# A change to a kernel

A Trainium2 kernel in Tile. Each change is traced through the code before it is run; then its result is given, and at the end why.

## The inputs

From the reference program:

~~~python
D_MODEL = 1024
BATCH = 1
SEQ = 1024
DEPTH = 1
GLA_HEADS = 4
GLA_DK = D_MODEL // (2 * GLA_HEADS)
GLA_DV = D_MODEL // GLA_HEADS
GLA_RANK = 16
GLA_TAU = 16.0
GLA_CHUNK = 64
MLSTM_HEADS = 4
MLSTM_INNER = D_MODEL
MLSTM_DH = MLSTM_INNER // MLSTM_HEADS
MLSTM_CONV = 4
MLSTM_BLOCK = 4
MLSTM_NBLK = MLSTM_INNER // MLSTM_BLOCK
MLSTM_CHUNK = 64
FOX_HEADS = 8
FOX_DH = D_MODEL // FOX_HEADS
FOX_QBLOCK = 128
N_BRANCH = 3
D_FF = ((8 * D_MODEL // 3 + 255) // 256) * 256
FFN_CONV = 3
EPS = 1e-6
IN_SPLITS = (
    GLA_HEADS * GLA_DK, GLA_HEADS * GLA_DK, GLA_HEADS * GLA_DV, GLA_RANK, GLA_HEADS * GLA_DV,
    MLSTM_INNER, MLSTM_INNER,
    FOX_HEADS * FOX_DH, FOX_HEADS * FOX_DH, FOX_HEADS * FOX_DH, FOX_HEADS, FOX_HEADS * FOX_DH,
    N_BRANCH * D_MODEL,
)
N_IN = sum(IN_SPLITS)
kernel_name = 'hybrid_gla_mlstm_fox_convffn'
_first_inputs = setup_inputs
_narrow_inputs = setup_inputs
~~~

The reference program's inputs, by name, type and shape:

~~~text
x: float32 [1, 1024, 1024]
norm_mix: float32 [1, 1024]
w_in: float32 [1, 1024, 12312]
b_gate: float32 [1, 3, 1024]
gla_w_lr: float32 [1, 16, 512]
gla_b_lr: float32 [1, 512]
gla_norm: float32 [1, 1024]
mlstm_conv_w: float32 [1, 4, 1024]
mlstm_conv_b: float32 [1, 1024]
mlstm_wq: float32 [1, 256, 4, 4]
mlstm_wk: float32 [1, 256, 4, 4]
mlstm_wv: float32 [1, 256, 4, 4]
mlstm_w_i: float32 [1, 3072, 4]
mlstm_b_i: float32 [1, 4]
mlstm_w_f: float32 [1, 3072, 4]
mlstm_b_f: float32 [1, 4]
mlstm_skip: float32 [1, 1024]
mlstm_norm: float32 [1, 1024]
fox_b_f: float32 [1, 8]
w_branch: float32 [1, 3, 1024, 1024]
w_out: float32 [1, 1024, 1024]
norm_ffn: float32 [1, 1024]
ffn_w_up: float32 [1, 1024, 5632]
ffn_conv_w: float32 [1, 3, 5632]
ffn_conv_b: float32 [1, 5632]
ffn_w_down: float32 [1, 2816, 1024]
norm_final: float32 [1024]
~~~

## The kernel

This version passes the check below. Parts that the changes do not touch are left out, as marked.

~~~python
from contextlib import ExitStack
import concourse.bass as bass
import concourse.tile as tile
from concourse import mybir
F32 = mybir.dt.float32
F32R = mybir.dt.float32r
BF16 = mybir.dt.bfloat16
I32 = mybir.dt.int32
AF = mybir.ActivationFunctionType
ALU = mybir.AluOpType
PSUM = bass.MemoryType.PSUM
P = 128
T = 1024
D = 1024
KT = 8
NFF = 22
EPS = 1e-6
BIG = 1e30
COLS = {}
_n = 0
for _name, _count in (
    ("nm", 8), ("nf", 8), ("bg", 24), ("blr", 4), ("gn", 8), ("cw", 32), ("cb", 8),
    ("sk", 8), ("mn", 8), ("fw", 132), ("fb", 44), ("gb", 1), ("fxb", 1),
):
    COLS[_name] = _n
# ... lines 26 to 38 stand in the diff
        self.src, self.xc, self.post, self.name, self.nk = (src1, src2), xc, post, name, nk
        self.done, self.wide, self.acc, self.load = done, wide, acc, load
# ... lines 41 to 66 stand in the diff
            yield prev, 3
        yield j, 6
        if prev is not None:
            yield prev, 4
# ... lines 71 to 78 stand in the diff
            yield j, p
class Kern:
    def __init__(self, ctx, tc, a):
        self.ctx, self.tc, self.nc, self.a = ctx, tc, tc.nc, a
        self.written = set()
        self.const = ctx.enter_context(tc.tile_pool(name="const", bufs=1))
        self.dram = ctx.enter_context(tc.tile_pool(name="dram", bufs=1, space=bass.MemoryType.DRAM))
        self.psa = ctx.enter_context(tc.tile_pool(name="psa", bufs=4, space=PSUM))
        self.psg = ctx.enter_context(tc.tile_pool(name="psg", bufs=4, space=PSUM))
        self.big = ctx.enter_context(tc.tile_pool(name="big", bufs=1, reuse_waits="tile"))
        self.swp = ctx.enter_context(tc.tile_pool(name="swp", bufs=1, reuse_waits="tile"))
        self.raw2 = self.sums = None
    def setup(self):
        c, nc, a = self.const, self.nc, self.a
        cst = c.tile([P, 3, P], F32, name="cst")
        nc.sync.dma_start(out=cst, in_=a["consts"][:, 1:4, :])
        self.mposT, self.mneg, self.m01T = (cst[:, i, :] for i in range(3))
# ... lines 96 to 109 left out
        else:
            self.y_d = self.dram.tile([3, KT, P, T], F32, name="y_d")
        self.g_d = self.dram.tile([24, P, T], F32, name="g_d")
        for n, c in (("z_d", 8), ("gq_d", 4), ("gk_d", 4), ("r_d", 8), ("fq_d", 8), ("fk_d", 8), ("fo_d", 8),
                     ("xc_d", 8), ("gv_d", 8), ("fv_d", 8)):
            setattr(self, n, self.dram.tile([c, P, T], F32, name=n))
# ... lines 116 to 118 left out
        self.f_d = self.dram.tile([NFF, P, T], F32, name="f_d")
        self.glr_d = self.dram.tile([16, T], F32, name="glr_d")
        self.nf_d = self.dram.tile([8, T], F32, name="nf_d")
# ... lines 122 to 126 left out
    def group(self, g, dt, name):
        return self.big.tile([P, 4, 2, 512] if dt is F32R else [P, 4, T], dt, tag=f"g{g}", name=name)
# ... lines 129 to 145 left out
    def stream(self, xc):
# ... lines 147 to 156 left out
        yield from gla(0, 0)
        yield from gla(1, 0)
        self.xms = {}
        for h in range(4):
            def dst(m, h=h):
                if 2 * h + m not in self.xms:
                    self.xms[2 * h + m] = self.mp.tile([P, T], F32, tag="xm", name="xm", bufs=3)
# ... lines 164 to 170 left out
        for h in range(4):
            if h > 1:
                yield from gla(h, 0)
            yield from gla(h, 1)
# ... lines 175 to 184 left out
    def norm(self, x, pool, vec):
        nc = self.nc
        junk = pool.tile([P, D], BF16, tag="xs", name="junk", bufs=4)
# ... lines 188 to 199 left out
    def turn4(self, xs, k):
        ps = self.pa()
        for i, x in enumerate(xs):
            self.tr(ps[:, i * P:(i + 1) * P], x[:, k * P:(k + 1) * P])
        return ps
    def blocks0(self, xs, pool, gain):
        nc = self.nc
        b = {}
        for n, k in enumerate((0, 4, 1, 5, 2, 6, 3, 7)):
            ps = self.turn4(xs, k)
# ... lines 210 to 216 left out
    def put(self, xc, n, i, src, base, eng=None):
        if n not in xc:
            xc[n] = {}
            xc["t", n] = self.group(base[n], F32R, f"x{n}")
        t = xc["t", n][:, i, :, :]
        self.split(src, t[:, 0, :], t[:, 1, :], eng)
        xc[n][i] = (t[:, 0, :], t[:, 1, :])
    def blocks1(self, xs, b, pool, gain, xc, base, qtile, ttile):
        nc = self.nc
        t1, b22 = [], []
        for i in range(4):
            ps = self.turn4(xs, i)
            t = ttile(i)
            nc.vector.scalar_tensor_tensor(out=t, in0=ps, scalar=self.col(gain, i), in1=b[i],
                                           op0=ALU.mult, op1=ALU.subtract)
            t1.append(t)
            self.put(xc, 5, i, t, base)
        yield
        for i in range(4):
            ps = self.turn4(xs, 4 + i)
            q = qtile(i)
            nc.scalar.activation(q, ps, AF.Copy, scale=self.col(gain, 4 + i))
            b22.append(q)
            nc.vector.tensor_tensor(out=t1[i], in0=q, in1=t1[i], op=ALU.subtract)
# ... lines 241 to 251 stand in the diff
            self.put(xc, 4, i, b[4 + i], base)
        yield
    def start(self, pool, xc, stream):
        xs = []
        def load(tt):
            x = pool.tile([P, D], F32, tag="x", name="x", bufs=4)
            self.nc.sync.dma_start(out=x, in_=self.a["x"][tt * P:(tt + 1) * P, :])
            return x
        xs = [load(0)]
        self.ident = self.const.tile([P, P], F32, name="ident")
        self.nc.sync.dma_start(out=self.ident, in_=self.a["consts"][:, 0, :])
        xs += [load(tt) for tt in range(1, 4)]
        self.setup()
        xs = [self.norm(x, pool, i % 2) for i, x in enumerate(xs)]
        b = self.blocks0(xs, pool, "nm")
        xs = [load(tt) for tt in range(4, 8)]
# ... lines 268 to 282 stand in the diff
        wm = pool.tile([P, 8, 40], F32, name="wm")
        nc.sync.dma_start(out=wm, in_=self.a["w_misc"])
        wh = pool.tile([P, 8, 40], F32R, name="wmh")
        wl = pool.tile([P, 8, 40], F32R, name="wml")
        self.split(wm, wh, wl)
        glr = pool.tile([16, T], F32, name="glr")
        z = pool.tile([8, T], F32, name="fxz")
        e = pool.tile([8, T], F32, name="fxe")
        for hf in range(2):
            sl = slice(512 * hf, 512 * hf + 512)
            parts = [(n, 4 * kh) for n, kh in (((1, 0), (2, 1)), ((1, 0), (5, 0), (3, 1)))[hf]]
            ps = self.pa()
            for m, (n, k0) in enumerate(parts):
                for i in range(4):
                    xh, xl = xc[n][i]
                    k = k0 + i
                    first, last = m == 0 and i == 0, m == len(parts) - 1 and i == 3
                    self.mm(ps[0:40, :], wh[:, k, :], xh, first, False)
                    self.mm(ps[0:40, :], wh[:, k, :], xl, False, False)
                    self.mm(ps[0:40, :], wl[:, k, :], xh, False, last)
# ... lines 303 to 307 left out
        nc.vector.tensor_tensor_scan(e, self.ones[0:8, 0:1].broadcast_to([8, T]), z, 0.0,
# ... lines 309 to 317 left out
    def mx_post(self, mp, gx, pre):
# ... lines 319 to 337 left out
        for h in range(4):
# ... lines 339 to 345 left out
            for jj in range(2):
                j = 2 * h + jj
                while ("mx", j) not in self.written:
                    yield
                xm = self.xms.pop(j)
# ... lines 351 to 353 left out
                acc = mp.tile([P, T], F32, tag="acc", name="acc", bufs=2)
                nc.vector.tensor_scalar(acc, xm, self.col("cw", 24 + j), self.col("cb", j),
                                        op0=ALU.mult, op1=ALU.add)
                for tap in range(3):
                    s = 3 - tap
                    nc.vector.scalar_tensor_tensor(
                        out=acc[:, s:], in0=xm[:, :T - s], scalar=self.col("cw", 8 * tap + j),
# ... lines 361 to 376 left out
                for hf in (1, 0):
# ... lines 378 to 387 left out
                    halves.append((ah, al))
                nc.sync.dma_start(out=self.xc_d[j], in_=acc)
                yield
                for hf, (ah, al) in zip((1, 0), halves):
                    for w in range(2):
                        ps = self.pa()
                        for n, (b, x) in enumerate(((bh, ah), (bh, al), (bl, ah))):
# ... lines 395 to 404 left out
                    for n, (w, x) in enumerate(((uh, ah), (uh, al), (ul, ah))):
# ... lines 406 to 408 left out
    def mgate(self, mp, gx, pre, rcols, decb, mw_d):
# ... lines 410 to 468 left out
        for i, x in enumerate((am, em, wa)):
# ... lines 470 to 475 left out
    def mlstm(self, pool, rcols, decb, mw_d):
        nc, a = self.nc, self.a
        N = 32
        qks, vas, mbs, qss, Pms, kws, nums = ({} for _ in range(7))
        state = [None]
        def split2(src, name, bufs, eng=None):
            hi = pool.tile(list(src.shape), F32R, tag=f"{name}h", name=f"{name}h", bufs=bufs)
            lo = pool.tile(list(src.shape), F32R, tag=f"{name}l", name=f"{name}l", bufs=bufs)
# ... lines 484 to 506 left out
        def local(g):
            h, c = divmod(g, 8)
            qk = qks.pop(g)
# ... lines 510 to 523 left out
            nc.vector.scalar_tensor_tensor(out=Pm, in0=ps[:, 0:P], scalar=1.0 / 16.0, in1=mbs.pop(g)[:, 0, :],
                                           op0=ALU.mult, op1=ALU.mult)
            Pms[g] = split2(Pm, "Pm", 2)
        def carry(g):
            h, c = divmod(g, 8)
            vh, vl = vas.pop(g)
            Ph, Pl = Pms.pop(g)
            pi = self.pa()
            terms = []
            if c:
                C, Ch, Cl = state[0]
                qh, ql = qss.pop(g)
# ... lines 536 to 538 left out
            for n, (w, x) in enumerate(terms):
                self.mm(pi[:, 0:258], w, x, n == 0, n == len(terms) - 1)
            if c < 7:
                kh, kl = kws.pop(g)
# ... lines 543 to 559 left out
        def finish(hh):
            h, hf = divmod(hh, 2)
            num = nums.pop(hh)
# ... lines 563 to 599 left out
        for s in range(N + 2):
# ... lines 601 to 607 left out
            if 0 <= s - 2 < N:
                carry(s - 2)
                if (s - 2) % 4 == 3:
                    side.append(finish((s - 2) // 4))
# ... lines 612 to 615 left out
        while side:
            self.tick(side)
            yield
    def tick(self, side):
        for g in list(side):
            if next(g, self) is self:
# ... lines 622 to 624 left out
    def gla(self, pool):
# ... lines 626 to 631 left out
        halves, vs, os_, kms, qxs, kss, kts, ats = ({} for _ in range(8))
        S = pool.tile([P, 256], F32, name="S")
        state = [None]
        def split2(src, name, bufs, eng=None):
            hi = pool.tile(list(src.shape), F32R, tag=f"{name}h", name=f"{name}h", bufs=bufs)
            lo = pool.tile(list(src.shape), F32R, tag=f"{name}l", name=f"{name}l", bufs=bufs)
# ... lines 638 to 675 left out
        def values(hh):
            h, q = divmod(hh, 2)
            vs[hh] = [[pool.tile([P, 2, 256], F32R, tag=f"v{w}", name=f"v{w}", bufs=3) for w in "hl"] for _ in range(2)]
            for i in range(2):
# ... lines 680 to 688 left out
                for n, (vh, vl) in enumerate(vs[hh]):
                    self.split(ps[:, 2 * n:2 * n + 2, :], vh[:, :, sl], vl[:, :, sl])
        def prep(g):
            qi, ki, dec, _ = halves[g // 4]
            c = g % 4
            t0 = slice(c * P, c * P + 64)
            t1 = slice(c * P + 64, (c + 1) * P)
            kms[g] = km = pool.tile([P, P], F32, tag="km", name="km", bufs=2)
            nc.gpsimd.tensor_scalar(km[:, 0:64], ki[:, t0], dec[:, c, 0:1], None, op0=ALU.mult)
            nc.gpsimd.tensor_copy(out=km[:, 64:128], in_=ki[:, t1])
            if g % 8:
                qx = pool.tile([P, P], F32, tag="qx", name="qx", bufs=2)
                nc.gpsimd.tensor_copy(out=qx[:, 0:64], in_=qi[:, t0])
                nc.gpsimd.tensor_scalar(qx[:, 64:128], qi[:, t1], dec[:, c, 0:1], None, op0=ALU.mult)
# ... lines 703 to 706 left out
        def local(g):
            qi, ki, dec, _ = halves[g // 4]
# ... lines 709 to 711 left out
            self.mm(ps[:, 64:128], kms.pop(g), qi[:, c * P + 64:(c + 1) * P], True, True)
            nc.vector.copy_predicated(out=att[g % 2], mask=m01, data=ps[:, 0:128])
            ats[g] = split2(att[g % 2], "att", 2, nc.gpsimd)
            if g % 8 < 7:
                pt = self.pa()[:, 0:P]
                self.tr(pt, kss.pop(g))
                kts[g] = split2(pt, "kt", 2)
        def carry(g):
# ... lines 720 to 723 left out
            ah, al = ats.pop(g)
            terms = [(ah, vh), (ah, vl), (al, vh)]
            if c:
                qh, ql = qxs.pop(g)
                Sh, Sl = state[0]
                terms += [(qh, Sh), (ql, Sh), (qh, Sl)]
            for n, (w, x) in enumerate(terms):
                self.mm(po, w, x, n == 0, n == len(terms) - 1)
            if c < 7:
                pu = self.pa()[:, 0:256]
                kh, kl = kts.pop(g)
                for n, (w, x) in enumerate(((kh, vh), (kh, vl), (kl, vh))):
                    self.mm(pu, w, x, n == 0, n == 2)
                if c == 0:
                    nc.vector.tensor_copy(out=S, in_=pu)
                else:
                    nc.vector.scalar_tensor_tensor(out=S, in0=S, scalar=d12[:, c % 4:c % 4 + 1], in1=pu,
                                                   op0=ALU.mult, op1=ALU.add)
                state[0] = split2(S, "S", 1)
            o = pool.tile([P, 256], F32, tag="o", name="o", bufs=6)
            os_.setdefault(g // 4, []).append(o)
            nc.scalar.copy(out=o, in_=po)
        def finish(hh):
            h, hf = divmod(hh, 2)
            o = os_.pop(hh)
# ... lines 749 to 771 left out
        for _ in prologue(0):
            self.tick(side)
            yield
        while side:
            self.tick(side)
            yield
        for s in range(N + 2):
            if s < N:
                while s // 4 not in halves:
# ... lines 781 to 787 left out
            if 0 <= s - 2 < N:
                g = s - 2
                carry(g)
                if g % 4 == 3:
                    side.append(finish(g // 4))
                if g % 4 == 0 and g // 4 < 7:
                    side.append(values(g // 4 + 1))
            if s % 4 == PRO and s // 4 < 7:
                side.append(prologue(s // 4 + 1))
            self.tick(side)
            yield
        while side:
            self.tick(side)
            yield
    def fox(self, pool):
        nc = self.nc
        sc = float(128 ** -0.5)
        heads, vals, qs_, ogs, Ls, pts, pvs = ({} for _ in range(7))
        def load_k(h):
            self.need(("fk", h))
            nf = pool.tile([P, T], F32, tag="nf", name="nf")
            nc.sync.dma_start(out=nf, in_=self.nf_d[h, :].partition_broadcast(P))
            kh = pool.tile([P, T], F32R, tag="kh", name="kh")
            kl = pool.tile([P, T], F32R, tag="kl", name="kl")
# ... lines 812 to 816 left out
            heads[h] = (nf, kh, kl)
        def load_v(h):
            self.need(("fv", h))
            xs = []
            for q in range(2):
                x = pool.tile([P, 512], F32, tag="fin", name="fv", bufs=1)
                nc.sync.dma_start(out=x, in_=self.fv_d[h][:, 512 * q:512 * q + 512])
                xs.append(x)
# ... lines 825 to 827 left out
            for q, x in enumerate(xs):
# ... lines 829 to 835 left out
        def load_q(u):
# ... lines 837 to 842 left out
            nc.scalar.activation(qh, x, AF.Copy, scale=sc)
            nc.vector.scalar_tensor_tensor(out=ql, in0=x, scalar=sc, in1=qh.bitcast(F32),
                                           op0=ALU.mult, op1=ALU.subtract)
            qs_[u] = (qh, ql)
        def probs(u, g):
            h, p = u
            tb = 2 * p + g
            nf, kh, kl = heads[h]
# ... lines 851 to 855 left out
            nc.gpsimd.tensor_tensor(out=nfm, in0=nf[:, ts_], in1=self.mneg, op=ALU.add)
# ... lines 857 to 859 left out
            last = -3.0e38
            ns = 0
            for s0 in range(0, n, 512):
# ... lines 863 to 870 left out
                if e0 > s0:
                    parts.append((slice(s0, e0), nf[:, s0:e0]))
                if s0 <= tb * P < s1:
                    parts.append((ts_, nfm))
                for dst, add in parts:
                    nc.vector.tensor_tensor_reduce(
                        out=L[:, dst], in0=pl[:, dst.start - s0:dst.stop - s0], in1=add, scale=1.0,
                        scalar=last, op0=ALU.add, op1=ALU.max, accum_out=sm[:, ns:ns + 1])
                    last = sm[:, ns:ns + 1]
                    ns += 1
            w = (tb + 1) * P
            nc.vector.tensor_scalar(sm[:, 4:5], last, -1.0, None, op0=ALU.mult)
# ... lines 883 to 904 left out
        def mix(u, c):
            h, p = u
            vh, vl = vals[h]
            hi, lo = pts.pop((u, c))
# ... lines 909 to 929 left out
        side.append(load_v(0))
# ... lines 931 to 936 left out
        for n, u in enumerate(units):
# ... lines 938 to 940 left out
            steps = max(p + 2, 3)
            for i in range(steps):
                if p == 3 and h < 7:
                    if i == 0:
                        load_k(h + 1)
                    if i == 3:
                        side.append(load_v(h + 1))
                if i <= p:
                    turn(u, i)
                j = i - (steps - p - 1)
                if 0 <= j <= p:
                    mix(u, j)
# ... lines 953 to 958 left out
    def combos(self, n, block, xc, base, order, ytile, ttile, engs):
# ... lines 960 to 966 left out
        for p in order:
            for i in range(n):
# ... lines 969 to 978 left out
                    engs[p].tensor_tensor(out=src, in0=src, in1=b, op=ALU.subtract)
                elif p == 6:
                    b = load(1, i, 1)
                    src = ts[i]
                    engs[p].tensor_tensor(out=src, in0=b, in1=src, op=ALU.subtract)
                elif p == 7:
                    src = load(0, i, 0)
                    engs[p].tensor_tensor(out=src, in0=ts[i], in1=src, op=ALU.subtract)
                else:
                    src = load(1, i, 0)
                    engs[p].tensor_tensor(out=src, in0=src, in1=ts[i], op=ALU.subtract)
                due.append((p, i, src))
                if len(due) > LAG:
                    q, m, t = due.pop(0)
                    self.put(xc, q, m, t, base)
                yield
# ... lines 995 to 1001 stand in the diff
            pool, mg = env["late"], env["mg"]
            j = 2 * p + m
            sl = slice(512 * (1 - hf), 512 * (1 - hf) + 512)
            th = pool.tile([P, 512], F32, tag="gth", name="gth", bufs=2)
            nc.sync.dma_start(out=th, in_=self.g_d[8 * b + j][:, sl])
            if y is not None:
                t = x if (m, hf) == (1, 1) else y
                nc.vector.tensor_tensor(out=t, in0=x, in1=y, op=ALU.add)
                x = t
            o = mg[j // 4][:, j % 4, sl]
            nc.vector.scalar_tensor_tensor(out=th if n else o, in0=th, scalar=1.0, in1=x, op0=ALU.add, op1=ALU.mult)
            if n:
                nc.gpsimd.tensor_tensor(out=o, in0=o, in1=th, op=ALU.add)
        def kept(nm):
            return env["late"].tile([P, 512], F32, tag="s5", name=nm, bufs=4) if nm == "s5" else None
        return Job(a["w_br"][8 * b + 2 * p], a["w_br"][8 * b + 2 * p + 1], xc, post, "br", wide=True, kept=kept)
    def out_job(self, env, p, xc, rows, done):
        nc = self.nc
        def load(job):
            mg = env["mg"]
            for i in range(2):
                rows[2 * p + i] = r = self.raw_tile(job, "x2")
                nc.sync.dma_start(out=r, in_=self.a["x"][(2 * p + i) * P:(2 * p + i + 1) * P, :])
            return [mg[kh][:, :, (2 * p + i) * P:(2 * p + i + 1) * P] for i in range(2) for kh in range(2)]
        def acc(m, hf, b):
            o = rows[2 * p + m][:, 512 * hf:512 * hf + 512]
            nc.vector.scalar_tensor_tensor(out=o, in0=b, scalar=0.5, in1=o, op0=ALU.mult, op1=ALU.add)
        return Job(None, None, xc, None, "wo", wide=True, acc=acc, load=load, done=lambda: done(p))
    def wsplit(self, a, nm):
        hi = self.swp.tile([P, 512], F32R, tag="sh", name=f"{nm}h", bufs=4)
        lo = self.swp.tile([P, 512], F32R, tag="sl", name=f"{nm}l", bufs=4)
        self.split(a, self.like(hi, a), self.like(lo, a))
        return hi, lo
    def like(self, t, a):
# ... lines 1036 to 1044 stand in the diff
            self.mm(bank, wh[:, ks], xh, start and k == 0, False, True)
            self.mm(bank, wh[:, ks], xl, False, False, True)
            self.mm(bank, wl[:, ks], xh, False, k == n - 1, True)
    def raw_tile(self, job, name):
        if job.second:
            return self.raw2.tile([P, T], F32, tag="raw2", name=name, bufs=4)
        return self.swp.tile([P, T], F32, tag="raw", name=name, bufs=4)
    def load_w(self, job):
        if job.load is not None:
            job.raw = job.load(job)
            return
        H = P * job.nk
        raw = []
        for src in job.src:
            r = self.raw_tile(job, f"{job.name}_raw")
            self.nc.sync.dma_start(out=r[:, 0:2 * H] if len(src.shape) == 2 else
                                   r[:, 0:2 * H].rearrange("p (j t) -> p j t", t=P), in_=src)
            raw.append(r)
        job.raw = [raw[i][:, H * k:H * k + H] for i in range(2) for k in range(2)]
    def prep(self, job, p):
        a11, a12, a21, a22 = job.raw
        def comb(t, a, b, op, nm):
            if t is None:
                if job.held is not None:
                    t = job.held.tile([P, 512], F32, tag="S", name=nm, bufs=4)
                else:
                    t = self.swp.tile([P, 512], F32, tag="ws", name=nm, bufs=3)
                t = self.like(t, a11)
            self.nc.gpsimd.tensor_tensor(out=t, in0=a, in1=b, op=op)
            return t
        place = job.sum1 if job.inplace and p != 5 else None
        if p == 1:
            src = a11
        elif p == 2:
            src = a12
        elif p == 4:
            src = a22
        elif p == 5:
            src = job.sum1 = comb(None, a21, a22, ALU.add, "sum1")
        elif p == 6:
            src = job.sum2 = comb(place, job.sum1, a11, ALU.subtract, "sum2")
        elif p == 7:
            src = comb(place, a11, a21, ALU.subtract, "sum3")
        else:
            src = comb(place, a12, job.sum2, ALU.subtract, "sum4")
        job.w[p] = self.wsplit(src, f"w{p}")
    def compute(self, job, p):
        nc, post, acc = self.nc, job.post, job.acc
        x = job.xc[p]
        def bank():
            return self.pa() if job.wide else self.pg()
        def keep(b, nm):
            t = job.kept(nm) if job.kept is not None else None
            if t is None:
                t = self.swp.tile([P, 512], F32, tag="sc", name=nm, bufs=4)
            nc.scalar.copy(out=t, in_=b)
            return t
        if p == 1:
            job.x = self.pg()
        elif p == 5:
            job.z = bank()
        elif p == 2:
# ... lines 1107 to 1113 stand in the diff
            elif p == 6 or p == 3:
                acc(0, 1, b)
            elif p == 5 or p == 7:
                acc(1, 1, b)
            elif p == 4:
                acc(1, 0, b)
        elif p == 1:
            job.s1 = keep(b, "s1")
        elif p == 5:
            job.s5 = keep(b, "s5")
        elif p == 6:
            job.u2 = keep(b, "u2")
        elif p == 2:
            post(0, 0, job.s1, b)
        elif p == 3:
            post(0, 1, job.u2, b)
        elif p == 7:
# ... lines 1131 to 1133 left out
        if p == 4 and job.done is not None:
            job.done()
        for f in job.after.get(p, ()):
            f()
    def gemms(self, seq):
        due = []
        while True:
            while len(due) <= AHEAD:
                nxt = next(seq, None)
                if nxt is None:
                    break
                job, p = nxt
                if job.raw is None:
                    self.load_w(job)
                self.prep(job, p)
                due.append(nxt)
            if not due:
                return
            self.compute(*due.pop(0))
            yield
    def to_tiles(self, outs):
        nc = self.nc
        def post(m, hf, x, y):
            dst = outs(m)[:, 512 * hf:512 * hf + 512]
            if y is None:
# ... lines 1159 to 1162 left out
    def to_dram(self, kinds):
        nc, st = self.nc, self.stp
        def post(m, hf, x, y):
# ... lines 1166 to 1169 left out
            if y is not None:
                nc.vector.tensor_tensor(out=t, in0=x, in1=y, op=ALU.add)
                src = t
            if kind == "raw":
                if y is None:
                    nc.scalar.copy(out=t, in_=x)
            elif kind == "tanh":
                if arg is None:
# ... lines 1178 to 1180 left out
            elif kind == "silu":
                th = t if y is None else x if (m, hf) == (1, 1) else y
# ... lines 1183 to 1186 left out
    def row_norm(self, pool, x, tt):
# ... lines 1188 to 1190 left out
        nc.sync.dma_start(out=self.x2_d[tt], in_=x)
# ... lines 1192 to 1194 left out
    def ffn_jobs(self, xc, tiles, bg):
        nc, a = self.nc, self.a
        def act(j, pool, ua, ug):
            cs = []
            for u, m in ((ua, j), (ug, NFF + j)):
                c = pool().tile([P, T], F32, tag="c", name="c", bufs=3)
                nc.scalar.activation(c, u, AF.Identity, scale=self.col("fw", 88 + m), bias=self.col("fb", m))
                yield
                for tap in range(2):
                    s = 2 - tap
                    nc.vector.scalar_tensor_tensor(out=c[:, s:], in0=u[:, :T - s], scalar=self.col("fw", 44 * tap + m),
                                                   in1=c[:, s:], op0=ALU.mult, op1=ALU.add)
                    yield
                cs.append(c)
            ca, cg = cs
            th = pool().tile([P, T], F32, tag="fth", name="fth", bufs=1)
# ... lines 1211 to 1217 left out
        for j in range(NFF):
# ... lines 1219 to 1223 left out
            def done(j=j, us=us):
                bg.append(act(j, lambda: tiles.pool, us[0], us[1]))
            yield Job(a["w_up"][j], a["w_up"][NFF + j], xc, self.to_tiles(dst), "up", done=done, wide=True)
    def down_job(self, p, k0, nk, acc, wait, xc):
        nc = self.nc
        def add(m, hf, b):
            def run():
                o = acc[2 * p + m][:, 512 * hf:512 * hf + 512]
                nc.vector.tensor_tensor(out=o, in0=o, in1=b, op=ALU.add)
            if 2 * p + m in acc:
                run()
            else:
                assert hf == 0 and m == 0
                wait.append(run)
        src = [self.f_d[k0:k0 + nk, :, (2 * p + m) * P:(2 * p + m + 1) * P].rearrange("j p t -> p j t")
               for m in range(2)]
        return Job(src[0], src[1], xc, None, "dn", nk=nk // 2, wide=True, acc=add)
    def finish(self, pool, x, tt, nfin):
        nc = self.nc
        junk = self.swp.tile([P, D], BF16, tag="ws", name="junk", bufs=3)
        sm = pool.tile([P, 3], F32, tag="fsm", name="fsm", bufs=3)
        nc.scalar.activation(junk, x, AF.Square, accum_out=sm[:, 0:1])
        self.rsqrt(sm[:, 2:3], sm[:, 0:1], 1.0 / D, sm[:, 1:2], 1)
        nc.vector.scalar_tensor_tensor(out=x, in0=x, scalar=sm[:, 2:3], in1=nfin, op0=ALU.mult, op1=ALU.mult)
# ... lines 1248 to 1265 stand in the diff
        stage = ctx.enter_context(ExitStack())
        right = ctx.enter_context(ExitStack())
        left = ctx.enter_context(ExitStack())
        cmb = ctx.enter_context(ExitStack())
        order = (1, 0, 2)
        xc = {}
        env = {}
        rows = {}
        V, G = nc.vector, nc.gpsimd
        def ytile():
            return env["cmb"].tile([P, 512], F32, tag="yb", name="yb", bufs=4)
        def ttile(i):
            return env["cmb"].tile([P, 512], F32, tag=f"T{i}", name="T")
        def wide(jobs):
            for p, j in enumerate(jobs):
                j.second, j.inplace = p > 1, True
            return jobs
        def branch_blocks(b):
            return lambda kh, i, hf: k.y_d[b, 4 * kh + i][:, 512 * (1 - hf):512 * (1 - hf) + 512]
        def dn_blocks(k0, nk):
            return lambda kh, i, hf: a["w_dn"][k0 + kh * (nk // 2) + i][:, 512 * hf:512 * hf + 512]
# ... lines 1287 to 1289 left out
        def sequence():
            ins = list(k.stream(xc))
            gemm = []
            for n, b in enumerate(order):
                x = {}
                jobs = wide([k.merge_job(env, n, b, p, x) for p in range(4)])
                gemm.append((jobs, list(rounds(jobs)), x, branch_blocks(b), {5: V, 6: V, 7: V, 4: V} if n else {5: G, 6: G, 7: G, 4: G}))
            x = {}
            jobs = wide([k.out_job(env, p, x, rows, ready.append) for p in range(4)])
            seq = [(jobs[i], p) for h in ((0, 1), (2, 3)) for p in (1, 2) for i in h]
            seq += list(rounds(jobs, (5, 6)))
            seq += list(rounds(jobs[0:2], (3, 7, 4))) + list(rounds(jobs[2:4], (3, 7, 4)))
            gemm.append((jobs, seq, x, out_blocks, {5: G, 6: G, 7: G, 4: G}))
            bases, m = [], 0
            for _ in gemm:
                bases.append({p: ROLL_BR[(m + i) % 5] for i, p in enumerate(ROUND)})
                m += 7
            def pieces():
# ... lines 1308 to 1319 stand in the diff
                    j.held = env["wide"]
                yield from seq
        def live(seq):
            for job, p in seq:
                if job is not None:
                    yield job, p
        with ExitStack() as top:
            k.stp = stage.enter_context(pool("stp", side="right"))
            stream = k.gemms(live(sequence()))
            with pool("start") as sp:
                k.start(sp, xc, stream)
            rws = top.enter_context(ExitStack())
            rp = rws.enter_context(pool("mrow"))
            rcols = rp.tile([P, 3, 32], F32, name="rcols")
            decb = rp.tile([P, 32], F32, name="decb")
            mw_d = k.dram.tile([8, 4, 2, P], F32, name="mw_d")
            gx = rp.tile([P, 8, 8], F32, name="gx")
            mxs = top.enter_context(ExitStack())
            k.mp = mxs.enter_context(pool("mx"))
            def mixers():
                pg = k.pa()
                yield from k.mx_post(k.mp, gx, pg)
                mxs.close()
                with pool("mg") as mp:
                    yield from k.mgate(mp, gx, pg, rcols, decb, mw_d)
                    yield from k.misc(mp, xc)
                with pool("mh") as hp:
                    yield from k.mlstm(hp, rcols, decb, mw_d)
                rws.close()
                with pool("gla") as gp:
                    yield from k.gla(gp)
# ... lines 1351 to 1363 stand in the diff
            next(stream)
        stage.close()
        late = ctx.enter_context(ExitStack())
        env["late"] = late.enter_context(pool("late", side="right"))
        env["mg"] = [k.group(g, F32, f"mg{g}") for g in (5, 6)]
        for _ in range(3 * 28):
            next(stream)
        late.close()
        lp = right.enter_context(pool("lead", side="right"))
        xc = {}
        bg = []
        class Tiles:
            pool = None
            def __call__(self, j, m):
                if m == 0 and j < LEADS:
                    return lp.tile([P, T], F32, name=f"ua{j}")
                return self.pool.tile([P, T], F32, tag="u", name="u", bufs=4)
        tiles = Tiles()
        chunks, k0 = [], 0
        for nk in DN_CHUNKS:
            chunks.append((k0, nk))
            k0 += nk
        acc, wait, dn = {}, [], {}
        def acc_row(p, i):
            acc[i] = p.tile([P, D], F32, name=f"acc{i}")
            nc.sync.dma_start(out=acc[i], in_=k.x2_d[i])
        def ffn():
            jobs = list(k.ffn_jobs(xc, tiles, bg))
            seqs, parts = [], []
            for c, (k0, nk) in enumerate(chunks):
                last = c == len(chunks) - 1
                x = {}
                ds = [k.down_job(p, k0, nk, acc, wait, x) for p in range(4)]
                ps = ORDER if last else ROUND
                base = {p: ROLL_DN[i] for i, p in enumerate(ps)}
                parts.append(k.combos(nk // 2, dn_blocks(k0, nk), x, base, ps,
                                      lambda: k.swp.tile([P, 512], F32, tag="ws", name="yb", bufs=3),
                                      lambda i: k.swp.tile([P, 512], F32, tag="sc", name="T", bufs=4),
                                      {5: G, 6: G, 7: G, 4: G}))
                if last:
                    for p, j in enumerate(ds):
                        j.second = p % 2 == 1
                        j.done = lambda p=p: dn["done"].extend((2 * p, 2 * p + 1))
                    seqs.append((ds, list(products(ds))))
                else:
                    wide(ds)
                    seqs.append((ds, list(rounds(ds))))
            def pieces():
# ... lines 1412 to 1423 stand in the diff
                        job.held = dn["pool"]
                    yield job, p
        ff = k.gemms(ffn())
        for _ in range(12):
            next(stream)
        cmb.close()
        with pool("oh", side="right") as hp:
            while len(ready) < 2:
                next(stream)
            for tt in range(4):
                k.row_norm(hp, rows[tt], tt)
            next(stream)
            b = k.blocks0([rows[tt] for tt in range(4)], hp, "nf")
            next(stream)
            for p in (1, 2):
                for i in range(4):
                    k.put(xc, p, i, b[i + 4 * (p - 1)], MAP_FF)
            for _ in stream:
                pass
            for tt in range(4, 8):
# ... lines 1444 to 1453 stand in the diff
            for g in list(bg):
                if next(g, bg) is bg:
                    bg.remove(g)
                    counts[0] += 1
        counts = [0]
        with pool("ffn") as fp:
            tiles.pool = fp
            while counts[0] < NFF:
                if counts[0] == LEADS and lp is not None:
                    right.close()
                    lp = None
                    k.raw2 = right.enter_context(pool("dnr", side="right"))
                    for i in (0, 2, 4):
                        acc_row(k.raw2, i)
                next(stream)
                for _ in range(4 if counts[0] + len(bg) == NFF else 1):
                    background()
        with pool("dn2") as ep:
            dn["pool"] = ep
            dn["done"] = []
            nfin = ep.tile([P, D], F32, name="nfin")
            for i in (6, 1, 3, 5, 7):
                acc_row(ep, i)
            for f in wait:
                f()
            nc.sync.dma_start(out=nfin, in_=a["norm_final"].partition_broadcast(P))
            for _ in stream:
                if dn["done"]:
                    i = dn["done"].pop(0)
                    k.finish(ep, acc[i], i, nfin)
            for i in dn["done"]:
                k.finish(ep, acc[i], i, nfin)
class Lazy:
    def __init__(self, make):
        self.make, self.gen = make, None
    def __next__(self):
        if self.gen is None:
            self.gen = self.make()
        return next(self.gen)
def layout(inputs):
    import numpy as np
    g = {n: np.asarray(v) for n, v in inputs.items()}
# ... lines 1496 to 1500 left out
    def fm(c0):
        units.append(kmajor(win[:, c0:c0 + P], 8))
# ... lines 1503 to 1528 left out
    def put(name, v, i=0):
        v = v.reshape(-1, P)
        cols[:, COLS[name] + i:COLS[name] + i + v.shape[0]] = v.T
    put("nm", g["norm_mix"][0])
    put("nf", g["norm_ffn"][0])
    put("bg", g["b_gate"][0].reshape(-1))
    put("blr", g["gla_b_lr"][0])
    put("gn", g["gla_norm"][0])
    for t in range(4):
        put("cw", g["mlstm_conv_w"][0, t], 8 * t)
    put("cb", g["mlstm_conv_b"][0])
    put("sk", g["mlstm_skip"][0])
    put("mn", g["mlstm_norm"][0])
    for t in range(3):
        put("fw", g["ffn_conv_w"][0, t], 44 * t)
    put("fb", g["ffn_conv_b"][0])
# ... lines 1545 to 1550 left out
    up = np.tril(np.ones((P, P), bool), -1)
    consts[:, 0, :] = np.eye(P, dtype=f)
    consts[:, 1, :][up] = BIG
    consts[:, 2, :][up.T] = -BIG
# ... lines 1555 to 1572 left out
def kernel(**inputs):
    import numpy as np
    import concourse.bacc as bacc
    from concourse.bass_utils import run_bass_kernel_spmd
# ... lines 1577 to 1582 left out
    args["out"] = nc.dram_tensor("out_0", (T, D), F32, kind="ExternalOutput").ap()
# ... lines 1584 to 1586 left out
    return r.results[0]["out_0"].reshape(1, T, D)
~~~

## The check

Each version is built for the chip and then run in the instruction-level simulator with its race detector on. The run must end, and the outputs must be finite and agree with the reference within bounds. A version can fail by a data race, a semaphore race, a deadlock, NaN or inf, wrong values, a read of memory that it has not written, or a refusal by the build. The simulator fills memory that was never written with NaN and refuses most reads of bytes that still belong to an earlier tile. Tile gives a tile its slot at its first write; tiles of one tag take their slots in the order in which the code first writes them, while other ready work may be reordered; a deadlock over slots is found when the kernel is built. The race detector takes semaphore waits and drains, with what follows from them, as order. Queue order serves between TensorE's matmuls and transposes, except in the row-tile case below; on another engine it does not order a compute instruction's write after an earlier compute instruction's read, whatever the distance. It also counts as data races, when nothing orders them, two engines on one PSUM bank and 32-partition quadrant, reads included; two matmuls from different row tiles of one tiling mode into one bank and quadrant; and two Pool instructions in which different Q7 cores both read or both write the same 16 partitions, the cores being counted from each operand's start partition. A wait on an engine's compute instruction covers its earlier compute instructions. Most reads of SBUF or PSUM bytes last written under another tensor's name are refused, padding included.

## Change 1, to the kernel above

~~~diff
--- before.py
+++ after.py
@@ -26,13 +26,13 @@
     _n += _count
 NCOLS = _n
 U_MX, U_MZ, U_GLA, U_FOX, U_GATE = 0, 8, 16, 40, 72
-MAP_IN = {1: 0, 5: 1, 6: 2, 2: 3, 7: 4, 3: 5, 4: 6}
-MAP_FF = {1: 3, 2: 4, 5: 0, 6: 1, 7: 2, 3: 5, 4: 6}
+MAP_IN = {1: 0, 2: 1, 5: 2, 6: 3, 3: 4, 7: 5, 4: 6}
+MAP_FF = {1: 3, 2: 4, 5: 0, 6: 1, 3: 2, 7: 5, 4: 6}
 ORDER = (1, 5, 6, 2, 7, 3, 4)
 ROUND = (1, 2, 5, 6, 3, 7, 4)
 LAG = 1
 ROLL_BR = (0, 1, 2, 3, 4)
-ROLL_DN = (3, 0, 1, 4, 2, 5, 6)
+ROLL_DN = (3, 4, 0, 1, 2, 5, 6)
 DN_CHUNKS = (8, 8, 6)
 class Job:
     def __init__(self, src1, src2, xc, post, name, nk=4, done=None, wide=False, acc=None, load=None, kept=None):
@@ -41,26 +41,10 @@
         self.kept = kept
         self.raw, self.w, self.after = None, {}, {}
         self.second, self.held, self.inplace, self.sum1 = False, None, False, None
-def products(jobs, lead=0):
+def products(jobs, lead=0, tail=0):
+    yield from rounds(jobs[:lead])
     prev = None
-    head = []
-    for n, j in enumerate(jobs):
-        if n < lead:
-            head.append(j)
-            yield j, 1
-            yield j, 2
-            if n < lead - 1:
-                continue
-            for i, h in enumerate(head):
-                yield h, 5
-                if i:
-                    yield head[i - 1], 3
-                yield h, 6
-                if i:
-                    yield head[i - 1], 4
-                yield h, 7
-            prev = j
-            continue
+    for j in jobs[lead:len(jobs) - tail]:
         yield j, 1
         yield j, 5
         if prev is not None:
@@ -71,8 +55,16 @@
         yield j, 2
         yield j, 7
         prev = j
+    if not tail:
+        yield prev, 3
+        yield prev, 4
+        return
+    last = list(rounds(jobs[len(jobs) - tail:]))
+    yield last[0]
     yield prev, 3
+    yield last[1]
     yield prev, 4
+    yield from last[2:]
 def rounds(jobs, ps=ROUND):
     for p in ps:
         for j in jobs:
@@ -241,11 +233,11 @@
             self.put(xc, 6, i, t1[i], base)
         yield
         for i in range(4):
+            self.put(xc, 3, i, b22[i], base)
+        yield
+        for i in range(4):
             nc.gpsimd.tensor_tensor(out=b[i], in0=t1[i], in1=b[i], op=ALU.subtract)
             self.put(xc, 7, i, b[i], base)
-        yield
-        for i in range(4):
-            self.put(xc, 3, i, b22[i], base)
         yield
         for i in range(4):
             nc.gpsimd.tensor_tensor(out=b[4 + i], in0=b[4 + i], in1=t1[i], op=ALU.subtract)
@@ -268,15 +260,16 @@
         for i in range(4):
             self.put(xc, 1, i, b[i], MAP_IN)
         next(stream)
+        next(stream)
         xs = [self.norm(x, pool, i % 2) for i, x in enumerate(xs)]
         for i in range(4):
             self.put(xc, 2, i, b[4 + i], MAP_IN, self.nc.gpsimd if i < 2 else None)
-        for _ in range(3):
+        for _ in range(2):
             next(stream)
-        for n, _ in enumerate(self.blocks1(xs, b, pool, "nm", xc, MAP_IN,
+        for _ in self.blocks1(xs, b, pool, "nm", xc, MAP_IN,
                                            lambda i: pool.tile([P, 512], F32, tag=f"q{i}", name=f"b22_{i}"),
-                                           lambda i: pool.tile([P, 512], F32, tag="xs", name="t1", bufs=4))):
-            for _ in range(1 if n < 2 else 2):
+                                           lambda i: pool.tile([P, 512], F32, tag="xs", name="t1", bufs=4)):
+            for _ in range(2):
                 next(stream)
     def misc(self, pool, xc):
         nc = self.nc
@@ -995,7 +988,6 @@
         while due:
             q, m, t = due.pop(0)
             self.put(xc, q, m, t, base)
-            yield
     def merge_job(self, env, n, b, p, xc):
         nc, a = self.nc, self.a
         def post(m, hf, x, y):
@@ -1036,9 +1028,9 @@
         if len(a.shape) == 2:
             return t[:, 0:a.shape[1]]
         return t[:, 0:a.shape[1] * a.shape[2]].rearrange("p (j t) -> p j t", t=a.shape[2])
-    def prod(self, bank, w, x, start):
+    def prod(self, bank, w, x, start, nk):
         wh, wl = w
-        n = len(x)
+        n = nk
         for k in range(n):
             ks = slice(k * P, (k + 1) * P)
             xh, xl = x[k]
@@ -1107,7 +1099,7 @@
             job.y = bank()
         b = {1: "x", 6: "x", 7: "x", 4: "x", 5: "z", 3: "z", 2: "y"}[p]
         b = getattr(job, b)
-        self.prod(b, job.w.pop(p), x, p in (1, 5, 2))
+        self.prod(b, job.w.pop(p), x, p in (1, 5, 2), job.nk)
         if acc is not None:
             if p == 1 or p == 2:
                 acc(0, 0, b)
@@ -1248,18 +1240,16 @@
         nc.sync.dma_start(out=self.a["out"][tt * P:(tt + 1) * P, :], in_=x)
 LEADS = 2
 PRO = 1
-RATE = 10
+RATE = 4
 MLX = 3
 NX = 110
 AHEAD = 2
+TAIL = 2
 def body(tc, stop=None, **a):
     def pool(name, side=None, **kw):
         return tc.tile_pool(name=name, bufs=1, side=side, reuse_waits="tile", **kw)
     def after(job, p, f):
         job.after.setdefault(p, []).append(f)
-    def steps(gen, n):
-        for _ in range(n):
-            next(gen, None)
     with ExitStack() as ctx:
         k = Kern(ctx, tc, a)
         nc = k.nc
@@ -1308,12 +1298,19 @@
                 for (jobs, seq, x, blocks, engs), base in zip(gemm, bases):
                     yield from k.combos(4, blocks, x, base, ROUND, ytile, ttile, engs)
             gen = pieces()
-            for p in ORDER:
-                after(ins[-1], p, lambda: steps(gen, 2))
-            for g in gemm:
+            made = [0]
+            def more(free):
+                for _ in range(2 if "cmb" in env else 0):
+                    if made[0] < 4 * free + LAG and next(gen, gen) is not gen:
+                        made[0] += 1
+            for n, (job, p) in enumerate(rounds(ins[-TAIL:])):
+                after(job, p, lambda n=n: more(min(5, (n + 1) // TAIL)))
+            for m, g in enumerate(gemm):
                 for n, (job, p) in enumerate(g[1]):
-                    after(job, p, lambda c=2 if g is gemm[0] and n < 6 else 1: steps(gen, c))
-            yield from products(ins, LEADS)
+                    left = [q for _, q in g[1][n + 1:]]
+                    whole = [q in left for q in ROUND + (left[0] if left else 0,)].index(bool(left))
+                    after(job, p, lambda f=5 + 7 * m + (whole if left else 7): more(f))
+            yield from products(ins, LEADS, TAIL)
             yield None, 0
             for jobs, seq, x, blocks, engs in gemm:
                 for j in jobs:
@@ -1351,13 +1348,12 @@
                 with pool("fox") as fp:
                     yield from k.fox(fp)
             mix = mixers()
-            for n in range(12, 12 + 7 * 45):
+            n = 14
+            while next(mix, mix) is not mix:
+                if n >= NX and n % RATE == RATE - 1:
+                    next(mix, None)
                 next(stream)
-                next(mix, None)
-                if n >= NX and n % RATE == RATE - 1 or n >= 300:
-                    next(mix, None)
-            for _ in mix:
-                pass
+                n += 1
         env["wide"] = k.raw2 = left.enter_context(pool("wide"))
         env["cmb"] = cmb.enter_context(pool("cmb"))
         while ("g", 23) not in k.written:
@@ -1412,12 +1408,19 @@
                 for g in parts:
                     yield from g
             gen = pieces()
-            for p in ORDER:
-                after(jobs[-1], p, lambda: steps(gen, 2))
-            for n, (ds, seq) in enumerate(seqs):
-                for m, (job, p) in enumerate(seq):
-                    after(job, p, lambda c=2 if n == 0 and m < 14 else 1: steps(gen, c))
-            yield from products(jobs, LEADS)
+            made = [0]
+            per = [nk // 2 for _, nk in chunks for _ in range(7)]
+            def more(free):
+                for _ in range(2):
+                    if made[0] < sum(per[:free]) + LAG and next(gen, gen) is not gen:
+                        made[0] += 1
+            for n, (job, p) in enumerate(rounds(jobs[-TAIL:])):
+                after(job, p, lambda n=n: more((n + 1) // TAIL))
+            for n, (job, p) in enumerate(q for ds, seq in seqs[:-1] for q in seq):
+                after(job, p, lambda n=n: more(7 + (n + 1) // 4))
+            for job, p in seqs[-1][1]:
+                after(job, p, lambda: more(99))
+            yield from products(jobs, LEADS, TAIL)
             for ds, seq in seqs:
                 for job, p in seq:
                     if p not in (1, 2):
@@ -1444,10 +1447,11 @@
                 k.row_norm(hp, rows[tt], tt)
             for _ in range(2 * LEADS):
                 next(ff)
-            for _ in k.blocks1([rows[tt] for tt in range(4, 8)], b, hp, "nf", xc, MAP_FF,
+            for n, _ in enumerate(k.blocks1([rows[tt] for tt in range(4, 8)], b, hp, "nf", xc, MAP_FF,
                                lambda i: k.swp.tile([P, 512], F32, tag="sc", name="b22", bufs=4),
-                               lambda i: env["wide"].tile([P, 512], F32, tag="S", name="t1", bufs=4)):
-                pass
+                               lambda i: env["wide"].tile([P, 512], F32, tag="S", name="t1", bufs=4))):
+                for _ in range(LEADS if n < 3 else 0):
+                    next(ff)
         left.close()
         stream = ff
         def background():
~~~

### Trace

1. The hunks in order.
   - `MAP_IN`, `MAP_FF` and `ROLL_DN` are permuted: group tags g0..g6.
   - `products` runs its leads as `rounds` and gains a `tail`: raw, ws, sc, PSUM.
   - `blocks1` puts 3 before 7.
   - `start` makes 14 stream steps instead of 12.
   - `combos` loses the yield in its last flush.
   - `prod` takes `nk`.
   - `RATE` is 4 and `TAIL` is 2; `steps` is removed.
   - The merge pieces are metered by `more(free)`, guarded by `"cmb" in env`.
   - The mixer loop ends with `mix`.
   - The down-projection pieces are metered by another `more`.
   - The second `blocks1` drives `ff` twice per yield for n<3.

2. Start. `rounds(jobs[:2])` gives p=1,1,2,2,5,5,6,6,3,3,7,7,4,4. Two steps follow put 1, two follow put 2, and two follow each of the five yields in the order 5,6,3,7,4. Each product finds its `xc[p]`, and 2+2+10 = 14 equals the new `n = 14`.

3. Raw tiles at a tail: (A,1), (prev,3), (B,1), (prev,4), with `bufs=4`. B's second DMA waits for prev's second tile, which is read last by the split of a22 for (prev,4). That split comes later in code but needs nothing from the DMA: (B,1) splits only a11 from the first tile. No cycle.

4. Merge pieces. `combos` puts with LAG 1. Without the final yield, `made` pieces always mean `made-1` puts, so `4 * free + LAG` gives exactly 4*free puts. The tail frees p=1,2,5,6,3, which are groups 0,1,2,3,4 in `MAP_IN`, matching `ROLL_BR`. Out pieces end at out product index 8 (111, then 112 and the flush), within the 12 steps before `cmb.close()`. `misc` reads `xc` inside `mix`, which ends before `env["cmb"]` exists.

5. Mixer length. There are 48 input jobs, hence 336 products. The old loop gave 315+46 = 361 mixer steps, plus a drain. The new one reaches 361 at n=322, exactly where the tail starts. A mixer longer by roughly 15 steps would leave x[1] incomplete. The yield total and `need` are in left-out lines, so nothing is concluded here.

6. Second `blocks1`. Does `b22` in tag sc collide with the kept tiles? After yield 0, s5 of both leads holds two of the four slots until p=7. b22_0 and b22_1 take the others. b22_2 needs b22_0, whose readers are the t1 subtract and put(3,0). The latter needs only g2, last used by the output projection's p=4, whose products are all issued. It can run ahead. The two u2 tiles then follow b22_2 and b22_3. Three yields stop before p=7, whose post with m=1 would need `tiles.pool`, still None. Tight, but closed.

7. The end of the up projection. Jobs A and B are the last two, taken by `rounds(jobs[-TAIL:])`: A1,B1,A2,B2,A5,B5,A6,B6,A3,B3,A7,B7,A4,B4. Limits are `sum(per[:free]) + LAG` with per=4. After n=0 made=1, n=1: 3, n=2: 5, n=3: 7, n=4: 9, n=5: 11, n=6: 13. Piece 9 is the first of p=5, since pieces 1-8 are p=1 and p=2.

8. What do p=5 pieces allocate? The down combos use `lambda i: k.swp.tile([P, 512], F32, tag="sc", name="T", bufs=4)`. The ts load itself is left out, but p=6 uses `src = ts[i]`, p=7 reads `ts[i]`, and the final branch (p=4) reads `in1=ts[i]`. So each T lives from p=5 through p=4 of that chunk.

9. The up jobs use the same tag: `keep` falls to `self.swp.tile([P, 512], F32, tag="sc", name=nm, bufs=4)`, because `kept` is None and `acc` is None. `wide=True` changes only the bank. The `job.after` callbacks run after the keep. First writes of sc therefore run:
   - n=4: s5(A), then T0.
   - n=5: s5(B), then T1, T2.
   - n=6: u2(A), then T3.
   - n=7: u2(B).
   s1(A) and s1(B) are already released at p=2. The fifth live tile is T2.

10. Which of the four holders can release before T2 is written?
   - s5(A) pairs with the second (1,1) part at p=7, as `elif p == 5 or p == 7: acc(1, 1, b)` shows for the other form. Product A7 accumulates into the same bank x that `job.u2 = keep(b, "u2")` copies after A6. A7 must wait for that copy, which writes u2(A), a sc tile after T2 in order.
   - s5(B) likewise waits for B7, behind u2(B).
   - T0 and T1 wait for the p=4 pieces.

11. Could the p=4 pieces run early and free T0? They follow the p=7 pieces in code. p=7 does `src = load(0, i, 0)` into a ws tile (`bufs=3`), released after its put into g5 (`ROLL_DN` for 7). Group 5 still holds `xc[7]` (`MAP_FF[7]` = 5), which A7 and B7 read. The put waits for A7, three ws tiles fill, and the fourth p=7 piece stops, so no p=4 piece is reached. T0 stays held. The cycle closes: T2 → s5(A) → A7 → u2(A) → T2.

12. Did the earlier order avoid this? One last job ran 1,5,6,2,7,3,4 with two pieces per product. Pieces 9 and 10 (T0,T1) came after p=7, when s5 was spent and only u2 remained. Pieces 11 and 12 came after p=3, when u2 was spent. That peaks at four and explains why the pass does not carry over. Down jobs have `acc` and keep nothing.

13. Remaining places. After B4, `background()` runs four times per step, so the loop ends after about three down products if the act tail is short. That stays before p=5 and `dn["pool"]`. The last chunk's groups 3,4,0,1,2,5,6 match the freeing order. `prod` with nk 4 or 3 agrees with the pieces.

14. Weighing. The sc cycle rests on first-write order within one tag, and reordering other ready work cannot open it. It is found while the kernel is built. The mixer length is only a possibility. Forecast: a slot deadlock over sc in the tail of the up projection.

Verdict before the run: it deadlocks (chance of passing: 12 in 100).

### Result

The version deadlocked.

~~~text
DeadlockException: Deadlock detected!
Tile dn_raw_22669 (needed by I-22670, InstDMACopy from kernel.py::1052) is waiting for a slot of tag 'raw2' of pool 'dnr' (bufs=4); all of that tag's slots are held by dn_raw_21973, dn_raw_21975, dn_raw_22015, dn_raw_22017.
Tile dn_raw_21897 (needed by I-21898, InstDMACopy from kernel.py::1052) is waiting for a slot of tag 'raw' of pool 'swp' (bufs=4); all of that tag's slots are held by up_raw_21439, up_raw_21441, up_raw_21486, up_raw_21488.
Tile T_21710 (needed by I-21711, InstDMACopy from kernel.py::971) is waiting for a slot of tag 'sc' of pool 'swp' (bufs=4); all of that tag's slots are held by T_21672, T_21702, s5_21664, s5_21698.
Tile sum4_21716 (needed by I-21717, InstTensorTensor from kernel.py::1065) is waiting for a slot of tag 'ws' of pool 'swp' (bufs=3); all of that tag's slots are held by sum2_21645, sum2_21679, yb_21708.
If the tiles on a line above must be live at the same time, raise bufs= for their tag or give some of them another tag.
  line 1588, in kernel: with tile.TileContext(nc) as tc:
~~~

## Trying a fix

Step 9 found it: T_21710 is its T2, and the four `sc` holders are T0 (T_21672), T1 (T_21702), s5(A) and s5(B). The `raw2`, `raw` and `ws` lines follow. Repair: no T piece before B7, the last reader of a kept tile, within the existing four slots.

~~~diff
--- before.py
+++ after.py
@@ -1411,10 +1411,10 @@
             made = [0]
             per = [nk // 2 for _, nk in chunks for _ in range(7)]
-            def more(free):
+            def more(free, most=99):
                 for _ in range(2):
-                    if made[0] < sum(per[:free]) + LAG and next(gen, gen) is not gen:
+                    if made[0] < min(most, sum(per[:free]) + LAG) and next(gen, gen) is not gen:
                         made[0] += 1
             for n, (job, p) in enumerate(rounds(jobs[-TAIL:])):
-                after(job, p, lambda n=n: more((n + 1) // TAIL))
+                after(job, p, lambda n=n: more((n + 1) // TAIL, sum(per[:2]) if n < 6 * TAIL - 1 else 99))
             for n, (job, p) in enumerate(q for ds, seq in seqs[:-1] for q in seq):
                 after(job, p, lambda n=n: more(7 + (n + 1) // 4))
~~~

Eight pieces stand until B7 (n=11); T0 to T3 then come after every `s5` and `u2` is spent. The counts reach 10, 12, 14, then 16 after the first down product, ahead of the 9, 13 and 17 that p=2, 5 and 6 need. The risk is `ws`: piece 8's tile waits in code for piece 9, so its put must be scheduled ahead of sum2(B). It depends on nothing later, which makes a pass likely. Chance of passing: 80 in 100.

The patched version passed the check.

The run confirms that the build now orders every piece and that the outputs agree; the patched version was not run on a chip. The patch cures the fault. It issues the pieces later: `made` stands at 8 from n=4 to n=10, and is 14 instead of 27 after B4. That piece 8 holds a `ws` tile, and that B7 reads the last kept tile, rest on left-out lines. Tile could place that put early enough.

## Why change 1 failed

Deciding rule, from the slot rule of the check: tiles of one tag take their slots in the order in which the code first writes them, so when every slot is held, at least one holder must be releasable without the waiting tile or a later tile of that tag. The old tail kept one job's tiles and reached the p=5 pieces only after its p=7, so four `sc` slots were enough.

On a chip. The build stops while the instructions are being ordered, so no program exists and nothing reaches a chip.

The trace in hindsight. The forecast was right. Steps 7 to 10 decided it: limits 1, 5, 5, 9, 9, 13 give `made` 1, 3, 5, 7, 9, 11, so T0 starts while s5(A) is held, and T1 and T2 come while s5(A) and s5(B) are both held.

Step 5, "reaches 361 at n=322, exactly where the tail starts", is false. 308 plain steps plus 53 extra give 361 at n=321, and the first tail product is index 320, since 14 tail and 2 `prev` products end the 336.

Step 11, "three ws tiles fill, and the fourth p=7 piece stops", is false. The message shows `ws` stopped before any p=7 piece, at a weight sum, held by two earlier sums and one `yb`.

Step 5's mixer length and step 13's "about three down products" rested on left-out lines. Step 6's doubt is settled: no b22 tile is in the message, and the patched version passed with those lines unchanged.

To carry over. When a product order is changed from one job at a time to paired jobs while helper pieces are issued between products, list every tile of each shared tag in first-write order with its last reader, and, wherever a tile finds every slot held, check that some holder can be released without that tile or a later one of the tag.
